# A change to a kernel

A Trainium2 kernel in raw Bass. Each change is traced through the code before it is run; then its result is given, and at the end why.

## The inputs

From the reference program:

~~~python
D_MODEL = 1024
BATCH = 1
SEQ = 512
DEPTH = 2
N_MEM = 256
NORM_EPS = 1e-6
A_HEAD_DIM = 64
A_WIDTH = D_MODEL // 2
A_HEADS = A_WIDTH // A_HEAD_DIM
A_DECAY_LORA = 64
A_ICLR_LORA = 64
A_GATE_LORA = 128
A_COLS = 3 * A_WIDTH + A_DECAY_LORA + A_ICLR_LORA + A_GATE_LORA
A_GN_EPS = 64e-5
B_HEAD_DIM = 64
B_WIDTH = D_MODEL // 2
B_HEADS = B_WIDTH // B_HEAD_DIM
B_COLS = 4 * B_WIDTH
RET_CHUNK = 128
ROPE_BASE = 10000.0
HYB_COLS = A_COLS + B_COLS
C_HEAD_DIM = 64
C_V_DIM = 2 * C_HEAD_DIM
C_HEADS = D_MODEL // C_V_DIM
Q_BLOCK = 128
REL_BUCKETS = 32
REL_MAX_DIST = 128
X_HEADS = 4
X_HEAD_DIM = D_MODEL // X_HEADS
D_FF = 4 * D_MODEL
N_EVEN = (DEPTH + 1) // 2
N_ODD = DEPTH // 2
MEM_LEN = 256
EPS = 1e-6
NEG_INF = -1e30
FORCE_SCORE = 1e4
POOL_WIDTH = D_MODEL // 2
POOL_WINDOWS = (2, 4, 8, 16)
POOL_GROUPS = len(POOL_WINDOWS)
POOL_GROUP_DIM = POOL_WIDTH // POOL_GROUPS
DN_WIDTH = D_MODEL - POOL_WIDTH
DN_HEAD_DIM = 128
DN_HEADS = DN_WIDTH // DN_HEAD_DIM
def setup_inputs(seed=0):
    out = dict(first_inputs(seed))
    for name, value in second_inputs(seed + 1).items():
        if name != "x":
            out[name + "_2"] = value
    return out
def setup_inputs(seed=0):
    import zlib
    import numpy as np
    out = dict(_drawn_inputs(seed))
    spreads = {}
    factors = {'mem_norm_w': 8.0,
     'norm_cross_w': 8.0,
     'rwkv_w2': 5.689,
     'rwkv_ln_w': 6.351,
     'rwkv_ln_b': 4.937,
     'ret_ln_w': 5.169,
     'diff_lq1': 5.17,
     'diff_lq2': 8.0,
     'diff_ln_w': 6.114,
     'a_o_norm_2': 3.269,
     'c_ln_2': 3.265,
     'c_pe_k_2': 8.0,
     'c_pe_v_2': 2.906,
     'xa_ln_2': 8.0,
     'xa_mem_ln_2': 6.455}
    for name, (base, spread) in spreads.items():
        noise = np.random.default_rng([zlib.crc32(name.encode()), seed]).standard_normal(out[name].shape)
        drawn = base * np.exp(spread * noise) if base else spread * noise
        out[name] = jnp.asarray(drawn.astype(out[name].dtype))
    for name, factor in factors.items():
        out[name] = (out[name] * factor).astype(out[name].dtype)
    return out
~~~

## The kernel

This version passes the check below. Parts that the changes do not touch are left out, as marked.

~~~python
from contextlib import ExitStack, contextmanager
from functools import partial
import math
import numpy as np
import concourse.bass as bass
from concourse import mybir
F32 = mybir.dt.float32
F32R = mybir.dt.float32r
ACT = mybir.ActivationFunctionType
ALU = mybir.AluOpType
AX = mybir.AxisListType
P = 128
# ... lines 13 to 15 left out
KD = D // P
NT = T // P
NM = M // P
FF = 4 * D
# ... lines 20 to 27 left out
NSA_HEADS, NSA_GROUPS, HD = 16, 4, 64
CMP_LEN, CMP_STRIDE = 32, 16
N_CMP = T // CMP_STRIDE - 1
# ... lines 31 to 37 left out
def mlp_blocks(w1, w2, layer):
    G = FF // 512
# ... lines 40 to 45 left out
def weight_plan():
    plan = {}
# ... lines 48 to 84 left out
    out, at = {}, 0
# ... lines 86 to 142 left out
class Signal:
    def __init__(self, sem):
        self.sem, self.total, self.base = sem, 0, 0
# ... lines 146 to 148 left out
    def at(self, n):
        return self.base + n
class Core:
    def __init__(self, nc, ctx, dram):
# ... lines 153 to 170 left out
        self.before = self.tri[:, 0, :]
# ... lines 172 to 185 left out
    def v(self, name, col=0):
        at = self.vec_at[name][0] + col
        return self.vec[:, at:at + 1]
    @contextmanager
    def memory(self, side="left"):
        with ExitStack() as ctx:
            def sb(name, shape, dt=F32):
                self.uses[name] = self.uses.get(name, 0) + 1
                name = name if self.uses[name] == 1 else f"{name}_{self.uses[name]}"
                return ctx.enter_context(self.nc.sbuf_tensor(name, shape, dt, side=side))
# ... lines 196 to 210 left out
    def close_chain(self):
        self.block = None
        self.chain.close()
    def link(self, eng, ins, done):
        ins.then_inc(done.sem, done.up())
        eng.wait_ge(done.sem, done.total)
    def load_block(self, sp, b, source=None, width=None, at=None):
# ... lines 218 to 244 left out
class Tables:
    def __init__(self, c, signal, *loads):
        self.c, self.loads = c, loads
        self.landed = c.begin(signal)
# ... lines 249 to 251 left out
    def wait(self, eng):
        eng.wait_ge(self.landed.sem, self.landed.at(16 * len(self.loads)))
def linear(c, name, x_hi, x_lo, n_tok, forms, act_evac=None, dve_evac=None, norm=None, side=None, tables=None, beside=None, start=None):
# ... lines 255 to 257 left out
        w = width // KD
        n = w // P if form == "T" else n_tok // P
        shapes.append((form, w, tile, n))
        tile += n
# ... lines 262 to 271 stand in the diff
        parts = [range(KD * i // n, KD * (i + 1) // n) for i in range(n)]
        pe_side = {n: side.sums, n + 1: side.spread_roots}
        act_side = {n: side.roots.root}
        dve_side = {n: side.roots.refine}
        for i, part in enumerate(parts):
            act_side[i], act_side[n + 1 + i] = partial(side.squares, part), partial(side.hi_parts, part)
            dve_side[i], dve_side[n + 1 + i] = partial(side.add_squares, part), partial(side.apply, part)
    late = norm and norm.late
    with c.stage("linear_tile_taken", "linear_tile_scaled") as (block, taken, scaled):
        if beside:
            beside.tiles_taken = taken
        if norm:
            norm.emit(block, None if blocks[0][0] else blocks[0])
        if side:
            @block.sync
            def _(sp):
                side.load(sp)
            @block.gpsimd
            def _(pool):
                side.lo_parts(pool)
        @block.sync
        def _(sp):
            if start:
                start.sp(sp)
            if tables:
                tables.issue(sp)
            for i, b in enumerate(blocks):
                c.load_ahead(sp, b[0] + 1 + RAW)
                if beside:
                    beside.sp(sp, i)
        @block.tensor
        def _(pe):
            for i, ((b, _, _), (form, w, t0, n)) in enumerate(zip(blocks, shapes)):
# ... lines 305 to 307 left out
                for j in range(n):
# ... lines 309 to 320 left out
                    if start and t < 4:
                        start.pe_bank(pe, t)
                    for n_m, (a, x) in enumerate(products):
                        if start and t == 0 and n_m % 3 == 0:
                            start.pe_input(pe, n_m // 3)
                        if norm and t == 0 and n_m % 3 == 0:
                            norm.parts.wait_hi(pe, n_m // 3)
                        elif norm and t == 0 and n_m % 3 == 2:
                            norm.parts.wait_lo(pe, n_m // 3)
                        mm = pe.matmul(out, a, x, start=n_m == 0, stop=n_m == len(products) - 1)
# ... lines 331 to 336 stand in the diff
                    beside.pe(pe, i)
        def scale(dve, t, j, form, w):
            dve.wait_ge(c.tile_done.sem, first_tile + t + 1)
            dve.wait_ge(norm.row_ready.sem, norm.row_ready.at(1))
# ... lines 341 to 345 left out
        def work(eng, split, evac, side_steps, late_steps, scale, beside_step, start_step=None):
            for i, (form, w, t0, n) in enumerate(shapes):
                following = blocks[i][0] + 1
                if following < len(c.blocks) and not (late and i == 1):
                    split(eng, following, c.blocks[following][2])
                if late and i == 0:
                    if start_step:
                        start_step(eng)
                    late_steps[0](eng)
                    split(eng, following + 1, c.blocks[following + 1][2])
                    late_steps[1](eng)
                if side and side.plan and i in side_steps:
                    side_steps[i](eng)
                scale_first = late and scale and evac and i == len(shapes) - 1
                for t in range(t0, t0 + n) if scale_first else ():
                    scale(eng, t, t - t0, form, w)
                for t in range(t0, t0 + n):
                    if late and scale and not scale_first:
                        scale(eng, t, t - t0, form, w)
                    if evac:
                        if late:
                            eng.wait_ge(scaled.sem, scaled.at(t + 1))
                        else:
                            eng.wait_ge(c.tile_done.sem, first_tile + t + 1)
                        evac(eng, t, c.ps[:, t % 4, :], taken)
                if i in side_steps and not side.plan:
                    side_steps[i](eng)
                if beside_step:
                    beside_step(eng, i)
# ... lines 375 to 382 left out
class InverseRoots:
    def __init__(self, c, sums, dim, eps, col):
        self.c, self.sums, self.dim, self.eps = c, sums, dim, eps
        self.var, self.std, self.r, self.half, self.rstd = (col[:, i, :] for i in range(5))
        self.summed, self.var_ready, self.root_ready, self.step, self.ready = \
            (c.begin(n) for n in ("sum_ready", "var_ready", "root_ready", "root_step", "rstd_ready"))
# ... lines 389 to 400 left out
class TokenRoots:
    def __init__(self, c, name, sums, dim, eps, col, turn=0):
        self.c, self.sums, self.dim, self.eps, self.turn = c, sums, dim, eps, turn
        self.var, self.std, self.r, self.half, self.rstd = col
        open_signal = c.counter if turn else c.begin
        self.var_ready, self.root_ready, self.step = (open_signal(f"{name}_{part}") for part in ("var_ready", "root_ready", "root_step"))
    def variance(self, dve):
        dve.tensor_scalar(self.var, self.sums, 1.0 / self.dim, self.eps, ALU.mult, ALU.add).then_inc(self.var_ready.sem, self.var_ready.up())
# ... lines 409 to 418 left out
class Parts:
    def __init__(self, c, src, weight, hi, lo, name="x"):
        self.c, self.src, self.weight, self.hi, self.lo = c, src, weight, hi, lo
        self.hi_ready, self.lo_ready = c.begin(f"{name}_hi_ready"), c.begin(f"{name}_lo_ready")
# ... lines 423 to 432 left out
        ins.then_inc(self.lo_ready.sem, self.lo_ready.up())
    def wait_hi(self, pe, k):
        pe.wait_ge(self.hi_ready.sem, self.hi_ready.at(k + 1))
# ... lines 436 to 442 stand in the diff
        super().__init__(c, c.hT, weight, sb("t_x_hi", [P, KD, T], F32R), sb("t_x_lo", [P, KD, T], F32R))
# ... lines 444 to 450 stand in the diff
            sb = self.scope.__enter__()
            self.room = sb("a_x_hi", [P, KD, T], F32R), sb("a_x_lo", [P, KD, T], F32R), sb("a_both", [P, KD])
        else:
            self.scope, self.room = place.scope, place.room
        hi, lo, self.both = self.room
        self.pair = pair
        super().__init__(c, c.hT, (lambda k: self.both[:, k:k + 1]) if pair else weight, hi, lo, "next_x" if place else "x")
        self.both_ready = c.begin("faded")
# ... lines 459 to 466 left out
class Squares:
    def __init__(self, c):
        self.c, self.scope = c, c.memory("right")
        self.room = self.scope.__enter__()("a_square", [P, 3, T])
        self.total = self.room[:, 0, :]
        self.made, self.added = c.begin("square_ready"), c.begin("square_added")
# ... lines 473 to 483 left out
class Added:
    def __init__(self, c, ahead):
        self.c, self.ahead = c, ahead
# ... lines 487 to 493 left out
    def sp(self, sp, i):
        pass
# ... lines 496 to 499 left out
    def act(self, act, i):
        added = self.tiles_taken
        for t in (2 * i, 2 * i + 1):
            if t < Ahead.EARLY:
                act.wait_ge(added.sem, added.at(t + 1))
                self.ahead.hi_part(act, t)
                self.ahead.squares.square(act, t)
class Norm:
    POOL, plan = 3, None
    def __init__(self, c, src, n_tok, weight, out_hi, out_lo, buf, col, source=None, row=None, ahead=None):
        self.late, self.row, self.ahead = row is not None, row, ahead
        self.c, self.src, self.weight, self.hi, self.lo, self.buf, self.source = c, src, weight, out_hi, out_lo, buf, source
        self.n_tok, self.col, self.tiles_taken = n_tok, col, None
# ... lines 513 to 534 left out
    def sums(self, pe, added=KD - 1):
# ... lines 536 to 539 left out
    def spread_roots(self, pe):
# ... lines 541 to 544 left out
    def lo_part(self, eng, k, done):
        eng.wait_ge(self.hi_ready.sem, self.hi_ready.at(k + 1))
        eng.tensor_tensor(self.lo[:, k, :], self.buf[:, k, 0:self.n_tok], self.hi[:, k, :].bitcast(F32), ALU.subtract).then_inc(done.sem, done.up())
# ... lines 548 to 574 left out
    def late_products(self, pe, t):
        if t == 1:
            pe.wait_ge(self.c.tables.sem, 48)
            self.sums(pe)
        elif t == 2:
            self.spread_roots(pe)
# ... lines 581 to 602 left out
            self.opening(dve)
    def emit_parts(self, block, first):
        c, done = self.c, self.ahead.EARLY if self.ahead else 0
        @block.scalar
# ... lines 607 to 612 stand in the diff
        def _(dve):
            for k in range(done, KD):
                self.parts.lo_part(dve, k)
    def emit_whole(self, block):
# ... lines 617 to 631 left out
        def _(pe):
            self.sums(pe)
            self.spread_roots(pe)
# ... lines 635 to 638 left out
class SquaredNorm(Norm):
    def __init__(self, c, ahead, col, row):
        super().__init__(c, c.hT, T, None, ahead.hi, ahead.lo, ahead.squares.room, col, row=row, ahead=ahead)
        self.tiles_taken = c.counter("linear_tile_taken")
# ... lines 643 to 648 left out
    def late_products(self, pe, t):
        if t == 0:
            self.sums(pe, 1)
        elif t == 1:
            self.spread_roots(pe)
class FinalNorm:
    def __init__(self, c, norm, weight, sum_taken, taken, out):
        self.c, self.norm, self.weight, self.taken, self.out = c, norm, weight, taken, out
        self.sum_taken = lambda k: sum_taken.at(taken + k + 1)
        self.residual = sum_taken
        self.squared, self.added, self.summed, self.spread, self.applied, self.stored = \
            (c.begin(n) for n in ("kk_ready", "kk_summed", "mean_ready", "spread", "normed", "out_stored"))
        col = norm.col
        self.roots = TokenRoots(c, "ret", c.ps[:, 0, 0:NT], D, EPS, [col[:, i, :] for i in range(5)])
    def place(self, k):
        return self.norm.buf[:, 1 + (k - 1) % 2 if k else 0, :]
    def square(self, act, k):
        act.wait_ge(self.residual.sem, self.sum_taken(k))
# ... lines 667 to 700 left out
class DoubleNorm(Norm):
    def __init__(self, c, n_tok, first_weight, ahead, buf, buf2, col, row, row1):
        super().__init__(c, c.hT, n_tok, None, ahead.hi, ahead.lo, buf, col, row=row, ahead=ahead)
        self.first_weight, self.buf2, self.row1 = first_weight, buf2, row1
        n = n_tok // P
        self.r12, self.ratio = col[:, 11, 0:n], col[:, 12, 0:n]
        self.cols = [[col[:, 5 * m + i, 0:n] for i in range(5)] for m in range(2)]
# ... lines 708 to 759 left out
class Split:
    late = False
    def __init__(self, c, src, hi, lo):
        self.c, self.src, self.hi, self.lo = c, src, hi, lo
# ... lines 764 to 773 left out
HT = T // 2
FIRST, SECOND = slice(0, HT), slice(HT, T)
class MixedTokens:
    def __init__(self, c, x_hi, x_lo, sb, scratch):
        self.c, self.x = c, scratch
        self.t_hi, self.t_lo = ([sb(f"mlp_t_{part}{i}", [P, 4, HT], F32R)[:, :, :] for i in range(3)] for part in ("hi", "lo"))
        self.scaled, self.made, self.hi_ready, self.lo_ready = (c.begin(n) for n in ("scaled", "tokens_mixed", "mixed_hi_ready", "mixed_lo_ready"))
        low, high = slice(0, 4), slice(4, 8)
        self.t1, self.t3, self.t2, self.t4 = (scratch[:, k, q] for k, q in ((low, FIRST), (low, SECOND), (high, SECOND), (high, FIRST)))
        self.kept = [self.t1, self.t3, self.t2, self.t4]
        self.parts = [*zip(self.t_hi, self.t_lo), (x_hi[:, low, SECOND], x_lo[:, low, SECOND])]
        plain = lambda k, q: (x_hi[:, k, q], x_lo[:, k, q])
        self.operands = {"b11": plain(low, FIRST), "b21": plain(high, FIRST), "b22": plain(high, SECOND),
                         "t1": self.parts[0], "t3": self.parts[1], "t2": self.parts[2], "t4": self.parts[3]}
    def scale(self, act, tiles, weight):
        for k in tiles:
# ... lines 790 to 802 left out
        self.mix(dve, self.t4, self.t4, self.t2)
    def hi_part(self, act, n):
        act.wait_ge(self.made.sem, self.made.at(n + 1))
        act.activation(self.parts[n][0], self.kept[n], ACT.Copy).then_inc(self.hi_ready.sem, self.hi_ready.up())
# ... lines 807 to 813 stand in the diff
    tile0 = c.tile_done.total
    ends = [2, 4]
    for g in range(G - 1):
        ends += [ends[-1] + n for n in (5, 7, 11, 15)]
# ... lines 818 to 821 left out
    with c.memory() as sb:
        x_hi, x_lo = c.ahead.hi, c.ahead.lo
        norm = SquaredNorm(c, c.ahead, sb("norm_col", [P, 5, NT]), sb("norm_row", [P, T])[:, :])
# ... lines 825 to 829 left out
        sums = [sb("mlp_sum", [P, 2, HT])[:, :, :], room[:, 4:6, FIRST], room[:, 6:8, FIRST]]
        stream = c.dram["weights"][off0:off0 + len(blocks) * P * BW].rearrange("(b p w) -> b p w", p=P, w=BW)
        with c.stage("relu_ready", "u_ready", "u_hi_ready", "u_lo_ready", "sum_taken", "step_hi_made", "step_lo_made", "weights_mixed",
                     "copied", "products_added") as \
                (block, relu_ready, u_ready, u_hi_ready, u_lo_ready, sum_taken, step_hi, step_lo, weights_mixed, copied, added):
            norm.emit(block)
            mixed = MixedTokens(c, x_hi, x_lo, sb, room)
            ahead = Ahead(c, *following, place=c.ahead) if following else None
            ending = FinalNorm(c, norm, *final[:1], sum_taken, 8 * (G - 1), *final[1:]) if final else None
# ... lines 839 to 850 left out
            def groups(eng, group, counts):
# ... lines 852 to 866 left out
            def weights_landed(eng, at, n):
                b = b0 + n(1)
                eng.wait_ge(c.landed[b % RAW].sem, at(lambda g: 16 * ((b0 + n(g)) // RAW + 1)))
            @block.scalar
            def _(act):
# ... lines 872 to 935 left out
                for n in range(2):
                    if n == 1 and b0 + 4 * G < len(c.blocks):
                        c.make_hi(act, b0 + 4 * G, c.blocks[b0 + 4 * G][2])
                    if ahead:
                        if n == 0:
                            ahead.wait_combined(act)
                        for k in ((0, 1, 2), (3, 4, 5, 6))[n]:
                            act.wait_ge(sum_taken.sem, sum_taken.at(8 * (G - 1) + k + 1))
# ... lines 944 to 949 left out
            def _(dve):
# ... lines 951 to 985 left out
                def sum_part(at, t, ends_at):
                    dve.wait_ge(c.tile_done.sem, at(lambda g: tile0 + ends_at(g) + t + 1))
                    dve.tensor_tensor(c.hT[:, t, :], c.hT[:, t, :], c.ps[:, 4 + t % 4, :], ALU.add).then_inc(sum_taken.sem, 1)
# ... lines 989 to 1073 left out
            def _(pe):
# ... lines 1075 to 1122 left out
                def back(g, at, n, before):
                    for j in range(2):
# ... lines 1125 to 1127 left out
                        for i in range(4):
                            if j:
                                pe.wait_ge(sum_taken.sem, at(lambda g: sum_taken.at(8 * g + i + 1)))
                            elif before:
                                pe.wait_ge(sum_taken.sem, at(lambda g: sum_taken.at(8 * g - 4 + i + 1)))
# ... lines 1133 to 1144 left out
                back(G - 1, lambda f: f(G - 1), lambda g: 4 * g + 2, True)
                if ending:
                    ending.finish_pe(pe, lambda pe: pe.wait_ge(added.sem, added.at(7 * (G - 1))))
            if ending:
# ... lines 1149 to 1158 stand in the diff
    def evac(act, t, psum, done):
        act.activation(dst[:, t, :], psum[:, 0:dst.shape[2]], ACT.Copy, scale=scale).then_inc(done.sem, done.up())
    return evac
class QuarterNorm(Norm):
    def __init__(self, c, weight, buf, col):
        super().__init__(c, c.hT, T, weight, None, None, buf, col)
        low, high = slice(0, 4), slice(4, 8)
        self.x11, self.x12, self.x21, self.x22 = (buf[:, k, q] for k, q in ((low, FIRST), (low, SECOND), (high, FIRST), (high, SECOND)))
# ... lines 1167 to 1183 left out
    def sp(self, sp, i):
        pass
    def pe(self, pe, i):
        pass
    def act(self, act, i):
        for t in (2 * i, 2 * i + 1):
            act.wait_ge(self.tiles_taken.sem, self.tiles_taken.at(t + 1))
            self.squares((t,), act)
    def dve(self, dve, i):
# ... lines 1193 to 1199 stand in the diff
               5: self.mix_others, 6: partial(self.lo_quarters, (3, 4)), 7: partial(self.lo_quarters, (5,))}
        return pe, act, dve
    def lo_parts(self, pool):
        pass
    def normalise(self, dve, tiles):
        dve.wait_ge(self.spread.sem, self.spread.at(1))
        for k in tiles:
# ... lines 1207 to 1240 left out
def linear_by_quarters(c, name, quarters, out, tiles_taken, kv_tiles):
# ... lines 1242 to 1250 left out
    first_product, sums = quarters.x12[:, 0:2, :], [quarters.x12[:, 2:4, :], quarters.x21[:, 0:2, :], quarters.x21[:, 2:4, :]]
    with c.stage("step_hi_made", "step_lo_made", "weights_mixed", "copied", "products_added") as (block, step_hi, step_lo, weights_mixed, copied, added):
# ... lines 1253 to 1261 left out
        def landed(eng, b):
            eng.wait_ge(c.landed[b % RAW].sem, 16 * (b // RAW + 1))
# ... lines 1264 to 1271 left out
        def _(act):
# ... lines 1273 to 1285 left out
            for n in range(units):
# ... lines 1287 to 1296 left out
                following = tops[n] + 2
# ... lines 1298 to 1300 left out
        def _(dve):
# ... lines 1302 to 1329 left out
            for n in range(units):
# ... lines 1331 to 1351 left out
                following = tops[n] + 2
# ... lines 1353 to 1385 left out
def output_and_cross(c, sb, out_name, y, cross):
# ... lines 1387 to 1417 left out
    c.ahead = Ahead(c, mlp_weight)
    c.ahead.squares = Squares(c)
    added = Added(c, c.ahead)
    linear(c, name + "_o", x_hi, x_lo, T, ["T"] * 4, dve_evac=added.evac, beside=added, start=o_ready)
class MemoryReady:
    def __init__(self, c, norm):
        self.norm, self.taken = norm, c.counter("linear_tile_taken")
        self.tiles = self.taken.total
        self.hi, self.lo_pool, self.lo_dve = norm.hi_ready.total, norm.lo_pool.total, norm.lo_dve.total
    def parts(self, eng):
        eng.wait_ge(self.norm.hi_ready.sem, self.hi)
        eng.wait_ge(self.norm.lo_pool.sem, self.lo_pool)
        eng.wait_ge(self.norm.lo_dve.sem, self.lo_dve)
    def pe_bank(self, pe, t):
        pe.wait_ge(self.taken.sem, self.tiles - 3 + t)
    def sp(self, sp):
        pass
    def pe_input(self, pe, k):
        if k == 0:
            self.parts(pe)
    def act(self, act):
        self.parts(act)
        act.wait_ge(self.taken.sem, self.tiles)
class HeadsReady:
    def __init__(self, exp_ready, turned_taken, o_lo_ready, last):
        self.exp_ready, self.turned_taken, self.o_lo_ready, self.last = exp_ready, turned_taken, o_lo_ready, last
    def pe_bank(self, pe, t):
        if t < 2:
            pe.wait_ge(self.exp_ready.sem, self.exp_ready.at(self.last + t))
        else:
            pe.wait_ge(self.turned_taken.sem, self.turned_taken.at(self.last + t - 2))
    def sp(self, sp):
        pass
    def pe_input(self, pe, k):
# ... lines 1452 to 1457 stand in the diff
    def wait(self, eng):
        eng.wait_ge(self.gated.sem, self.gated.at(4))
    def sp(self, sp):
        self.wait(sp)
    def act(self, act):
        self.wait(act)
    def pe_bank(self, pe, t):
        pass
    def pe_input(self, pe, k):
        pass
# ... lines 1468 to 1477 left out
        S = lambda n: c.ps[:, n % 2, :].rearrange("p (i m) -> p i m", m=M)
# ... lines 1479 to 1576 left out
def head_norm(c, y, n, heads, dim, eps, buf, center=False, gain=None, gate=None, out=None, early=None):
# ... lines 1578 to 1580 left out
    with c.memory() as sb, c.stage("mean_ready", "centered", "square_ready", "rstd_spread", "norm_ready", "gated") as \
# ... lines 1582 to 1629 left out
        def _(dve):
            roots.refine(dve)
            for j in range(n):
# ... lines 1633 to 1635 left out
                if gain:
                    ins = dve.scalar_tensor_tensor(y[:, j, :], y[:, j, :], gain(j), c.ps[:, 4 + j % 4, :], ALU.mult, ALU.mult)
# ... lines 1638 to 1643 left out
def diff_mixer(c, cross):
    H, lam_init = 8, 0.8 - 0.6 * math.exp(-0.3)
    with c.memory() as sb:
        o = sb("d_o", [P, H, T])
        gain = sb("d_gain", [P, 1])
        with c.memory() as sb2:
            qT, kT = sb2("d_qT", [P, H, T]), sb2("d_kT", [P, H, T])
            v = sb2("d_v", [P, NT, D])
            bias = sb2("d_bias", [P, H, T])
            neg_lam = sb2("d_neg_lam", [P, 1])
# ... lines 1654 to 1659 left out
                    b, i = divmod(t - 16, NT)
                    ins = act.activation(v[:, i, 256 * b:256 * b + 256], psum[:, 0:256], ACT.Copy)
                ins.then_inc(done.sem, done.up())
            with c.memory() as sb3:
# ... lines 1664 to 1670 stand in the diff
class DiffTables:
    FLIPS = 7
    def __init__(self, c, sb, bias, neg_lam, gain, H, lam_init):
        self.c, self.bias, self.neg_lam, self.gain, self.H, self.lam_init = c, bias, neg_lam, gain, H, lam_init
        self.bucket, self.table, self.rows, self.flip = sb("d_bucket", [33, T + P]), sb("d_table", [33, H]), sb("d_rows", [H, T + P]), sb("d_flip", [P, P])
        self.lam4 = sb("d_lam4", [P, 4, HD])
        self.lam_dot, self.lam_exp = sb("d_lam_dot", [P, 2]), sb("d_lam_exp", [P, 2])
        self.row_set, self.table_landed, self.rows_ready, self.rows_copied, self.rows_stored, self.bias_landed, self.flipped, self.taken_act, \
            self.taken_dve, self.lam_prod, self.lam_dot_ready, self.lam_exp_ready, self.lam_ready = \
            (c.begin(n) for n in ("mask_row_set", "table_landed", "rows_ready", "rows_copied", "rows_stored", "bias_landed", "bias_flipped",
                                  "bias_taken_act", "bias_taken_dve", "lam_prod_ready", "lam_dot_ready", "lam_exp_ready", "lam_ready"))
    def sp(self, sp, i):
# ... lines 1683 to 1689 left out
        elif i == 4:
# ... lines 1691 to 1694 left out
            sp.dma_start(self.bias[:, :, :], mirrored).then_inc(self.bias_landed.sem, self.bias_landed.up(16))
    def pe(self, pe, i):
# ... lines 1697 to 1702 left out
        elif i >= self.FLIPS and 2 * (i - self.FLIPS) < self.H:
# ... lines 1704 to 1710 left out
            for n in range(2):
                pe.matmul(c.ps[:, 6 + n, :], self.flip[:, :], self.bias[:, h + n, :], start=True, stop=True).then_inc(self.flipped.sem, self.flipped.up())
    def act(self, act, i):
        c = self.c
        if i == 2:
            for n in range(2):
                act.wait_ge(self.rows_ready.sem, self.rows_ready.at(n + 1))
                act.activation(self.rows[:, 320 * n:320 * n + 320], c.ps[0:self.H, 6 + n, 0:320], ACT.Copy).then_inc(self.rows_copied.sem, self.rows_copied.up())
        elif i == 4:
            act.wait_ge(self.lam_dot_ready.sem, self.lam_dot_ready.at(1))
            act.activation(self.lam_exp[:, :], self.lam_dot[:, :], ACT.Exp).then_inc(self.lam_exp_ready.sem, self.lam_exp_ready.up())
        elif i >= self.FLIPS and 2 * (i - self.FLIPS) < self.H:
            h = 2 * (i - self.FLIPS)
            act.wait_ge(self.flipped.sem, self.flipped.at(h + 1))
            act.activation(self.bias[:, h, :], c.ps[:, 6, :], ACT.Copy).then_inc(self.taken_act.sem, self.taken_act.up())
    def dve(self, dve, i):
        c = self.c
        if i == 0:
            dve.memset(self.table[32:33, :], MASKED).then_inc(self.row_set.sem, self.row_set.up())
            dve.tensor_scalar(self.gain[:, :], c.v("diff_ln_w"), 1.0 - self.lam_init, None, ALU.mult).then_inc(self.lam_ready.sem, self.lam_ready.up())
# ... lines 1731 to 1738 left out
        elif i >= self.FLIPS and 2 * (i - self.FLIPS) < self.H:
            h = 2 * (i - self.FLIPS) + 1
            dve.wait_ge(self.flipped.sem, self.flipped.at(h + 1))
            dve.tensor_copy(self.bias[:, h, :], c.ps[:, 7, :]).then_inc(self.taken_dve.sem, self.taken_dve.up())
def diff_core(c, sb, qT, kT, v, y, bias, neg_lam, gain, H):
# ... lines 1744 to 1751 left out
    sums, col = sb("d_sums", [P, NT * H]), sb("d_col", [P, 5, NT * H])
    by_head = lambda ap: ap.rearrange("p (h e) -> p h e", e=P)
    BATCHES = (slice(0, 3 * H), slice(3 * H, 4 * H))
    with c.stage("scores_ready", "logits_ready", "exp_ready", "inv_ready", "ratio_ready", "attn_ready", "turned",
# ... lines 1756 to 1814 left out
        def _(act):
# ... lines 1816 to 1838 left out
            def take_back(m):
                dst, src = back(m)
                act.wait_ge(turned_back.sem, turned_back.at(m + 1))
                act.activation(dst, src, ACT.Copy, scale=gain[:, :]).then_inc(back_act.sem, back_act.up())
# ... lines 1843 to 1860 left out
        def _(dve):
# ... lines 1862 to 1886 left out
            def take_back(m):
                dst, src = back(m)
                dve.wait_ge(turned_back.sem, turned_back.at(m + 1))
                dve.tensor_scalar(dst, src, gain[:, :], None, ALU.mult).then_inc(back_dve.sem, back_dve.up())
# ... lines 1891 to 2016 left out
class RwkvKeys:
    def __init__(self, c, sb, sh, a, kk, lw, cum, e, f, lora, rest, chunk_decay, mixed, tables):
        self.c, self.sh, self.k, self.gd, self.a, self.kk, self.lw, self.cum, self.e, self.f = c, sh, sh[:, 4:8, :], sh[:, 13, :], a, kk, lw, cum, e, f
        self.lora, self.rest, self.chunk_decay, self.mixed, self.tables = lora, rest, chunk_decay, mixed, tables
        self.pick, self.spreads = sb("r_head_pick", [P, 4, 8]), sb("r_head_spread", [8, 4, P])
        self.head_tables = Tables(c, "head_tables_landed", (self.pick[:, :, :], "head_pick"), (self.spreads[:, :, :], "head_spread"))
        self.var, self.std, self.root0, self.half = (e[0:8, n, :] for n in range(4))
        self.inv = self.std
        self.tanh, self.lora_done, self.sigmoid, self.squared, self.summed, self.var_ready, self.root, self.step, self.inv_ready, self.spread, \
            self.factor, self.exp_ready = \
            (c.begin(n) for n in ("tanh_ready", "lora_done", "sigmoid_ready", "kk_ready", "kk_summed", "kk_var_ready", "kk_root_ready", "step",
                                  "inv_ready", "spread", "gained", "exp_ready"))
    def sp(self, sp, i):
        if i == 0:
            self.head_tables.issue(sp)
    def pe(self, pe, i):
        c = self.c
        if i in (1, 2):
            if i == 1:
                self.tables.wait(pe)
                pe.wait_ge(c.tables.sem, 48)
# ... lines 2038 to 2046 left out
        elif i == 3:
            self.head_tables.wait(pe)
# ... lines 2049 to 2057 left out
    def act(self, act, i):
# ... lines 2059 to 2064 left out
        elif i in (1, 2):
            for n, j in enumerate((2 * i - 2, 2 * i - 1)):
                act.wait_ge(self.lora_done.sem, self.lora_done.at(2 * j + 2))
                act.activation(self.lw[:, j, :], c.ps[:, 4 + 2 * n, :], ACT.Sigmoid, bias=c.v("rwkv_w0", j)).then_inc(sigmoid.sem, sigmoid.up())
                act.activation(self.a[:, j, :], c.ps[:, 5 + 2 * n, :], ACT.Sigmoid, bias=c.v("rwkv_a0", j)).then_inc(sigmoid.sem, sigmoid.up())
# ... lines 2070 to 2087 left out
    def dve(self, dve, i):
        c, step, exp_ready = self.c, self.step, self.exp_ready
        if i == 2:
            dve.wait_ge(c.tables.sem, 48)
# ... lines 2092 to 2115 left out
def rwkv_mixer(c, y):
    y_a = y[:, 0:4, :]
    with c.memory() as sb:
        sh = sb("r_sh", [P, 14, T])
        lora, g2 = sb("r_lora", [P, HALF]), sb("r_g2", [P, HALF])
        tables = Tables(c, "lora_landed", (lora[:, :], "rwkv_lora"), (g2[:, :], "rwkv_g2"))
# ... lines 2122 to 2127 left out
        with c.memory() as sb2:
            x_hi, x_lo = sb2("r_x_hi", [P, KD, T], F32R), sb2("r_x_lo", [P, KD, T], F32R)
            PAD = 2
# ... lines 2131 to 2245 left out
def rwkv_chunks(c, sb, r, k, a, kk, tok_a, tok_b, tok_k, tok_v, chunk_decay, work, spare, free):
    H = 8
# ... lines 2248 to 2393 left out
class Rotary:
    def __init__(self, c, tables, q, k, rotary, swap, xi, zeta, other, kz, qx):
        self.c, self.tables, self.q, self.k, self.rotary, self.swap, self.xi, self.zeta = c, tables, q, k, rotary, swap, xi, zeta
        self.other, self.kz, self.qx = other, kz, qx
        self.swapped, self.part, self.rotated, self.turned, self.kz_ready = (c.begin(n) for n in ("swapped", "sin_part", "rotated", "turned", "kz_ready"))
    def sp(self, sp, i):
        pass
    def act(self, act, i):
        pass
    def pe(self, pe, i):
        c, taken = self.c, self.c.signals["linear_tile_taken"]
        if i == 2:
            self.tables.wait(pe)
# ... lines 2407 to 2426 left out
    def dve(self, dve, i):
        if i == 2:
            self.tables.wait(dve)
# ... lines 2430 to 2438 left out
def retention_mixer(c, y_b, early, gate_done):
    H = 8
    with c.memory() as sb:
# ... lines 2442 to 2444 left out
        tables = Tables(c, "ret_tables_landed", (rotary[:, :, :], "rotary"), (swap[:, :], "swap"), (dmat[:, :, :], "ret_dmat"),
# ... lines 2446 to 2470 left out
        sums, col = sb("t_sums", [P, NT, H]), sb("t_col", [P, NT, 5, H])
# ... lines 2472 to 2474 left out
        with c.stage("scores_done", "weighted", "update_done", "faded", "state_ready", "state_set", "o_done", "square_ready", "sum_ready", "normed", "turned", "gated") as \
# ... lines 2476 to 2535 left out
            def _(dve):
# ... lines 2537 to 2557 left out
                def sum_squares(p):
                    dve.wait_ge(square_ready.sem, square_ready.at(p + 1))
                    dve.tensor_reduce(sums[:, p, :], by_head(square[:, p % 2, :]), AX.X, ALU.add).then_inc(summed.sem, summed.up())
# ... lines 2561 to 2584 left out
class Pooling:
    PAD = 16
    def __init__(self, c, y_pool, u, s1, s2, inv, edge, w, norm):
        self.c, self.x, self.u, self.s1, self.s2, self.inv, self.edge, self.w, self.norm = c, y_pool, u, s1, s2, inv, edge, w, norm
        self.tables = Tables(c, "nsa_tables_landed", (inv[:, :, :], "pool_inv"), (w[:, :, :], "pool_w"))
        self.step, self.x_ready, self.done, self.scaled = (c.begin(n) for n in ("step", "x_ready", "y_done", "scaled"))
    def sp(self, sp, i):
        if i == 1:
            self.tables.issue(sp)
    def pe(self, pe, i):
        if i == 5:
            self.tables.wait(pe)
# ... lines 2597 to 2599 left out
    def act(self, act, i):
        if i == 6:
            for g in range(4):
                act.wait_ge(self.done.sem, self.done.at(g + 1))
                act.activation(self.x[:, g, :], self.c.ps[:, 4 + g, :], ACT.Copy, scale=self.c.v("a_pool_scale_2", g)).then_inc(self.scaled.sem, self.scaled.up())
    def dve(self, dve, i):
# ... lines 2606 to 2616 left out
        if i == 4:
            self.tables.wait(dve)
# ... lines 2619 to 2626 left out
def pool_delta_mixer(c, y):
    H, W = 4, 4
    y_dn = y[:, 4:8, :]
    with c.memory() as sb:
# ... lines 2631 to 2634 left out
        with c.memory() as sb2:
            x_hi, x_lo = c.ahead.hi, c.ahead.lo
            RING, PAD = 3, Pooling.PAD
            pad = sb2("g_pad", [P, RING, W - 1 + T])
            u, sums = sb2("p_u", [P, 4, PAD + T]), sb2("p_sums", [P, 2 * 4 * (PAD + T)])
# ... lines 2640 to 2676 left out
            linear(c, "pool_delta", x_hi, x_lo, T, ["T"] * 11, act_evac=evac, dve_evac=convolve, norm=norm,
                   beside=Pooling(c, y[:, 0:4, :], u, s1, s2, inv, edge, pool_w, norm))
# ... lines 2679 to 2707 left out
def delta_prepare(c, sb, ab, q, k, v, d, d_beta, tok_w, tok_v, tok_k, chunk_decay, carry, q_root):
    H, N = 4, T // CH
# ... lines 2710 to 2722 left out
    with c.stage("tables_landed", "act_step", "step", "square_ready", "sum_ready", "spread", "norm_ready", "turned", "turned_taken", "cols_done", "copied",
# ... lines 2724 to 2781 left out
        def _(act):
# ... lines 2783 to 2789 left out
            act.activation(soft[:, :], soft[:, :], ACT.Ln, bias=1.0).then_inc(act_step.sem, act_step.up())
# ... lines 2791 to 2840 left out
def delta_chunks(c, sb, work, q, tT, attnT, u0, wT, tok_w, tok_v, tok_k, chunk_decay, carry, q_root, o_buf, gate, y):
    H = 4
# ... lines 2843 to 2872 left out
    square, sums, col = sb("g_square", [P, 2, 2, P]), sb("g_sums", [P, 2 * T // CH]), sb("g_o_col", [P, 5, 2 * T // CH])
# ... lines 2874 to 2884 left out
        at = lambda hh: slice(P * hh, P * hh + P)
# ... lines 2886 to 2994 left out
def nsa_mixer(c, cross):
    with c.memory() as sb:
        q = sb("n_q", [P, 8, T])
        with c.memory() as sb2:
            kvc = sb2("n_kvc", [P, NSA_GROUPS + 1, T])
            ks, kw = sb2("n_ks", [P, NSA_GROUPS, T]), sb2("n_kw", [P, NSA_GROUPS, T])
            vs, vw = sb2("n_vs", [P, NT, 256]), sb2("n_vw", [P, NT, 256])
            gates, gates_by_token = sb2("n_gates", [P, NT, 48]), sb2("n_gates_by_token", [48, T])
            ckT, cv = sb2("n_ckT", [P, NSA_GROUPS * N_CMP]), sb2("n_cv", [P, 256])
            half = (slice(0, 64), slice(64, 128))
            w1, w2, any_key, dist = sb2("n_w1", [P, CMP_LEN, P]), sb2("n_w2", [P, 2, HD]), sb2("n_any", [P, NT]), sb2("n_dist", [P, T])
            inv_slope = sb2("n_inv_slope", [P, NSA_HEADS // 2])
            tables = Tables(c, "nsa_tables_landed", (w1[:, :, :], "cmp_w1"), (w2[:, :, :], "cmp_w2"), (any_key[:, :], "cmp_any"),
                            (dist[:, :], "neg_dist"), (inv_slope[:, :], "nsa_inv_slope"), (kvc[:, NSA_GROUPS, 0:CMP_LEN], "cmp_pe"))
            with c.stage("rows_cleared") as (block, cleared):
# ... lines 3010 to 3015 stand in the diff
                    for s in range(2):
                        ins = act.activation(kvc[half[kind], 2 * pair + s, :], psum[half[s], :], ACT.Copy)
                elif t < 12:
                    ins = act.activation(q[:, t - 4, :], psum, ACT.Copy, scale=HD ** -0.5)
                elif t == 12:
                    ins = act.activation(gates_by_token[:, :], psum[0:48, :], ACT.Sigmoid)
# ... lines 3022 to 3029 left out
                ins.then_inc(done.sem, done.up())
            cprobT = w1[:, :, :].rearrange("p (j l) d -> p j (l d)", j=NSA_HEADS // 2)
            with c.memory() as sb3:
# ... lines 3033 to 3039 stand in the diff
            nsa_core(c, sb2, q, ks, kw, vs, vw, gates, cprobT, cv, slots, dist, inv_slope)
        output_and_cross(c, sb, "c_out", q, cross)
class Compressed:
    def __init__(self, c, sb, tables, w1, w2, any_key, kvc, q, gates, gates_by_token, ckT, cv, cprobT):
        self.c, self.tables, self.w1, self.w2, self.any_key, self.kvc, self.q = c, tables, w1, w2, any_key, kvc, q
        self.gates, self.gates_by_token, self.ckT, self.cv, self.cprobT = gates, gates_by_token, ckT, cv, cprobT
# ... lines 3046 to 3057 left out
    def sp(self, sp, i):
        if i == 0:
            self.bias_table.issue(sp)
    def pe(self, pe, i):
        c, n, taken = self.c, self.n, self.tiles_taken
        if i == 2:
            self.tables.wait(pe)
            pe.wait_ge(taken.sem, taken.at(4))
            for l in range(CMP_LEN):
                for b in range(2):
                    rows = slice(64 * b, 64 * b + 64)
                    mm = pe.matmul(c.ps[:, 4 + b, 0:n + N_CMP].rearrange("p (g c) -> p g c", c=N_CMP), self.w1[rows, l, :],
                                   self.kvc[rows, :, l:l + CMP_STRIDE * (N_CMP - 1) + 1:CMP_STRIDE], start=l == 0, stop=l == CMP_LEN - 1)
                    if l == CMP_LEN - 1:
                        mm.then_inc(self.hidden_done.sem, self.hidden_done.up())
        elif i == 3:
            pe.wait_ge(self.hidden_ready.sem, self.hidden_ready.at(2))
            for s in range(2):
                pe.matmul(c.ps[64 * s:64 * s + 64, 6, 0:n], self.w2[:, 0, :], self.hidden[:, 0, :], start=True, stop=True)
# ... lines 3077 to 3098 left out
        elif i in (8, 9):
# ... lines 3100 to 3116 left out
    def act(self, act, i):
# ... lines 3118 to 3124 left out
        elif i == 3:
            act.wait_ge(self.cmp_done.sem, self.cmp_done.at(1))
            act.activation(self.ckT[:, :], c.ps[:, 6, 0:n], ACT.Copy).then_inc(self.cmp_taken.sem, self.cmp_taken.up())
            for s in range(2):
                rows = slice(64 * s, 64 * s + N_CMP)
                act.activation(self.cv[rows, :], c.ps[rows, 7, 0:256], ACT.Copy).then_inc(self.cmp_taken.sem, self.cmp_taken.up())
# ... lines 3131 to 3135 left out
        elif i in (8, 9):
# ... lines 3137 to 3140 left out
    def dve(self, dve, i):
# ... lines 3142 to 3145 left out
        elif i == 6:
            self.bias_table.wait(dve)
# ... lines 3148 to 3173 left out
        elif i in (8, 9):
# ... lines 3175 to 3178 left out
def nsa_core(c, sb, q, ks, kw, vs, vw, gates, cprobT, cv, slots, dist, inv_slope):
# ... lines 3180 to 3185 left out
    at = lambda s, m: slice(2 * m + s, 2 * m + s + 1)
    with c.stage("q_scaled", "scores_ready", "logits_ready", "exp_ready", "inv_ready", "probs_ready", "turned",
# ... lines 3188 to 3249 left out
        def take_turned(eng, n, parity, taken):
            for y, (s, m) in enumerate(pieces):
                if y % 2 == parity:
                    piece, w = 4 * n + y, P * (units[n][1] + 1)
                    eng.wait_ge(turned.sem, turned.at(piece + 1))
                    if n >= 2:
                        eng.wait_ge(o_ready.sem, o_ready.at(n - 1))
# ... lines 3257 to 3317 left out
def program(nc, dram, stop=99):
    with ExitStack() as ctx:
        c = Core(nc, ctx, dram)
        c.source, c.tables = c.begin("source_landed"), c.begin("tables_landed")
        landed = c.tables
# ... lines 3323 to 3332 left out
        def cross(l, mem_name, mem_weight, mem_at, weight, at, mlp_weight):
            return l, mem_name, lambda k: c.v(mem_weight, mem_at + k), lambda k: c.v(weight, at + k), lambda k: c.v(mlp_weight, at + k)
        def vectors(name):
            at, n = c.vec_at[name]
# ... lines 3337 to 3347 stand in the diff
        for step in steps[stop] if isinstance(stop, slice) else steps[:stop]:
            step()
def pack_weights(inputs):
    parts = []
# ... lines 3352 to 3367 left out
def pack_inputs(inputs):
    tiles = lambda a: np.ascontiguousarray(a[0].T.reshape(KD, P, -1).transpose(1, 0, 2))
# ... lines 3370 to 3372 left out
    arrays["x"] = tiles(inputs["x"])
    arrays["mem"] = tiles(inputs["mem"])
    arrays["mem_2"] = tiles(inputs["mem_2"])
# ... lines 3376 to 3382 left out
    w1 = [inputs[n][0].reshape(CMP_LEN, HD, P).transpose(1, 0, 2) for n in ("c_w1_k_2", "c_w1_v_2")]
    arrays["cmp_w1"] = np.concatenate(w1)
# ... lines 3385 to 3387 left out
def build(nc, shapes, stop=99):
    dram = {}
    for name, shape in shapes.items():
        dram[name] = nc.dram_tensor(f"in_{name}", shape, F32, kind="ExternalInput").ap()
    dram["bias_rows"] = nc.dram_tensor("bias_rows", (8, T + P), F32, kind="Internal").ap()
    dram["out"] = nc.dram_tensor("out_h", (P, KD, T), F32, kind="ExternalOutput").ap()
# ... lines 3394 to 3403 left out
~~~

## The check

Each version is built for the chip and then run in the instruction-level simulator with its race detector on. The run must end, and the outputs must be finite and agree with the reference within bounds. A version can fail by a data race, a semaphore race, a deadlock, NaN or inf, wrong values, a read of memory that it has not written, or a refusal by the build. The simulator fills memory that was never written with NaN and refuses most reads of bytes that still belong to an earlier tile.

## Change 1, to the kernel above

~~~diff
--- before.py
+++ after.py
@@ -262,10 +262,10 @@
     first_tile = c.tile_done.total
     for _, _, t0, n in shapes:
         c.tiles_end.append(first_tile + t0 + n)
-    pe_side, act_side, dve_side = {}, {}, {}
+    pe_side, pe_tiles, act_side, dve_side = {}, {}, {}, {}
     if side and side.plan:
         side.start()
-        pe_side, act_side, dve_side = side.plan()
+        pe_tiles, act_side, dve_side = side.plan()
     elif side:
         side.start()
         n = (len(blocks) - 2) // 2
@@ -331,6 +331,8 @@
                     mm.then_inc(c.tile_done.sem, c.tile_done.up())
                     if late:
                         norm.late_products(pe, t)
+                    if t in pe_tiles:
+                        pe_tiles[t](pe)
                 if i in pe_side:
                     pe_side[i](pe)
                 if beside:
@@ -436,7 +438,7 @@
     def wait_lo(self, pe, k):
         pe.wait_ge(self.lo_ready.sem, self.lo_ready.at(k + 1))
 class EarlyParts(Parts):
-    EARLY = KD
+    EARLY, source_done = KD, None
     def __init__(self, c, weight):
         self.scope = c.memory("right")
         sb = self.scope.__enter__()
@@ -444,7 +446,7 @@
     def close(self):
         self.scope.__exit__(None, None, None)
 class Ahead(Parts):
-    EARLY = KD - 1
+    EARLY, source_done = KD - 1, None
     def __init__(self, c, weight, pair=None, place=None):
         if place is None:
             self.scope = c.memory("right")
@@ -607,6 +609,8 @@
         def _(act):
             if self.tiles_taken:
                 act.wait_ge(self.tiles_taken.sem, self.tiles_taken.at(KD))
+            elif self.ahead and self.ahead.source_done:
+                self.ahead.source_done.act(act)
             for k in range(done, KD):
                 self.parts.hi_part(act, k)
         @block.vector
@@ -807,7 +811,7 @@
     def lo_part(self, dve, n):
         dve.wait_ge(self.hi_ready.sem, self.hi_ready.at(n + 1))
         dve.tensor_tensor(self.parts[n][1], self.kept[n], self.parts[n][0].bitcast(F32), ALU.subtract).then_inc(self.lo_ready.sem, self.lo_ready.up())
-def mlp(c, name, following=None, final=None):
+def mlp(c, name, following=None, final=None, chained=False):
     G = FF // 512
     blocks = c.where[name]
     b0, off0, _ = blocks[0]
@@ -1149,10 +1153,13 @@
                 @block.sync
                 def _(sp):
                     ending.finish_sp(sp)
-    c.close_chain()
+    if not chained:
+        c.close_chain()
     c.ahead.squares.close()
     if following:
         c.ahead = ahead
+        if chained:
+            c.ahead.source_done = PerceptronDone(sum_taken, 8 * G)
     else:
         c.ahead.close()
 def tile_evac(dst, scale=1.0):
@@ -1193,7 +1200,7 @@
         if i:
             self.add_squares((2 * i - 2, 2 * i - 1), dve)
     def plan(self):
-        pe = {0: self.sums, 1: self.spread_roots}
+        pe = {2: self.sums, 4: self.spread_roots}
         act = {1: self.roots.root, 3: partial(self.hi_quarters, (0,)), 4: partial(self.hi_quarters, (1, 2)), 6: partial(self.hi_quarters, (3, 4)),
                7: partial(self.hi_quarters, (5,))}
         dve = {0: partial(self.add_squares, (6, 7)), 1: self.roots.refine, 2: self.first_tiles, 3: self.second_tiles, 4: self.mix_first,
@@ -1452,6 +1459,22 @@
         pe.wait_ge(self.o_lo_ready.sem, self.o_lo_ready.at(2 * (k // 2) + 2))
     def act(self, act):
         pass
+class PerceptronDone:
+    def __init__(self, sum_taken, tiles):
+        self.sum_taken, self.tiles, self.cleared = sum_taken, sum_taken.at(tiles), None
+    def wait(self, eng):
+        eng.wait_ge(self.sum_taken.sem, self.tiles)
+    def sp(self, sp):
+        self.wait(sp)
+        if self.cleared:
+            sp.wait_ge(self.cleared.sem, self.cleared.at(1))
+    def act(self, act):
+        self.wait(act)
+    def pe_bank(self, pe, t):
+        if t == 1:
+            self.wait(pe)
+    def pe_input(self, pe, k):
+        pass
 class GateDone:
     def __init__(self, gated):
         self.gated = gated
@@ -1664,7 +1687,8 @@
                 x_hi, x_lo = c.ahead.hi, c.ahead.lo
                 linear(c, "diff", x_hi, x_lo, T, ["T"] * 8 + ["N"] * 4, act_evac=evac,
                        norm=Norm(c, c.hT, T, None, x_hi, x_lo, o, sb3("norm_col", [P, 5, NT]), row=sb3("norm_row", [P, T])[:, :], ahead=c.ahead),
-                       beside=DiffTables(c, sb3, bias, neg_lam, gain, H, lam_init))
+                       beside=DiffTables(c, sb3, bias, neg_lam, gain, H, lam_init), start=c.ahead.source_done)
+            c.close_chain()
             c.ahead.close()
             diff_core(c, sb2, qT, kT, v, o, bias, neg_lam, gain, H)
         output_and_cross(c, sb, "diff_out", o, cross)
@@ -3010,6 +3034,7 @@
                 @block.vector
                 def _(dve):
                     dve.memset(kvc[:, NSA_GROUPS, :], 0.0).then_inc(cleared.sem, cleared.up())
+            c.ahead.source_done.cleared = cleared
             def evac(act, t, psum, done):
                 if t < 4:
                     kind, pair = divmod(t, 2)
@@ -3033,7 +3058,8 @@
                 x_hi, x_lo = c.ahead.hi, c.ahead.lo
                 linear(c, "nsa", x_hi, x_lo, T, ["T"] * 8 + ["N"] + ["T"] + ["N"], act_evac=evac, tables=tables,
                        norm=Norm(c, c.hT, T, None, x_hi, x_lo, q, sb3("norm_col", [P, 5, NT]), row=sb3("norm_row", [P, T])[:, :], ahead=c.ahead),
-                       beside=Compressed(c, sb3, tables, w1, w2, any_key, kvc, q, gates, gates_by_token, ckT, cv, cprobT))
+                       beside=Compressed(c, sb3, tables, w1, w2, any_key, kvc, q, gates, gates_by_token, ckT, cv, cprobT), start=c.ahead.source_done)
+            c.close_chain()
             c.ahead.close()
             extra = sb2("n_slots", [P, 15, T])
             slots = [kvc[:, n, :] for n in range(5)] + [extra[:, n, :] for n in range(15)]
@@ -3337,11 +3363,11 @@
             return c.vec[:, at:at + n]
         steps = [
             lambda: hybrid(c, rwkv_retention_mixer, "hyb_out", cross(0, "mem", "mem_norm_w", 0, "norm_cross_w", 0, "norm_mlp_w")),
-            lambda: mlp(c, "mlp0", (lambda k: c.v("norm_mix_w", KD + k),)),
+            lambda: mlp(c, "mlp0", (lambda k: c.v("norm_mix_w", KD + k),), chained=True),
             lambda: diff_mixer(c, cross(1, "mem", "mem_norm_w", 0, "norm_cross_w", KD, "norm_mlp_w")),
             lambda: mlp(c, "mlp1", (None, (vectors("final_norm_w"), vectors("a_ln_2")))),
             lambda: hybrid(c, pool_delta_mixer, "a_out", cross(2, "mem_2", "xa_mem_ln_2", 0, "xa_ln_2", 0, "ff_ln_2")),
-            lambda: mlp(c, "mlp2", (lambda k: c.v("c_ln_2", k),)),
+            lambda: mlp(c, "mlp2", (lambda k: c.v("c_ln_2", k),), chained=True),
             lambda: nsa_mixer(c, cross(3, "mem_2", "xa_mem_ln_2", KD, "xa_ln_2", KD, "ff_ln_2")),
             lambda: mlp(c, "mlp3", final=(lambda k: c.v("final_ln_2", k), dram["out"])),
         ]
~~~

### Trace

1. The hunks, in order.
- `linear`: a new dict `pe_tiles`. A side with a `plan` now places its PE steps by tile `t`, and `pe_side` stays empty for it.
- `linear`, PE loop: `pe_tiles[t](pe)` after each tile's matmuls.
- `EarlyParts`, `Ahead`: class attribute `source_done = None`.
- `emit_parts`: ACT calls `source_done.act` before `hi_part(7)`.
- `mlp`: a `chained` flag skips `close_chain` and stores `PerceptronDone(sum_taken, 8 * G)`.
- `QuarterNorm.plan`: keys `{0, 1}` (blocks) become `{2, 4}` (tiles).
- `PerceptronDone`: SP, ACT and PE waits, with an optional `cleared`.
- `diff_mixer`, `nsa_mixer`: `start=c.ahead.source_done`, and `close_chain` after the linear. NSA also sets `cleared`.
- `steps`: `mlp0` and `mlp2` become chained.

2. Does moving the side's PE steps create a cycle? `Added.act` visits `(2 * i, 2 * i + 1)` and `["T"] * 4` makes eight tiles, so a block holds two tiles. `sums` moves from after tile 1 to after tile 2, and `spread_roots` from after tile 3 to after tile 4.
- i=0: DVE splits block 1, then runs `add_squares((6, 7))`. ACT splits block 1 and can evacuate tiles 0 and 1.
- i=1: both engines split block 2 before their side steps, because `split(eng, following, ...)` stands above `side_steps[i](eng)`. ACT then runs `root` and DVE runs `refine`.
- PE: tile 2 needs block 1, already split. `sums` follows and needs only the additions of i=0. Tile 3 needs nothing from `root`. Tile 4 needs block 2, already split, and bank 0, freed by the evacuation of tile 0. `spread_roots` follows.
- i=2: both engines split block 3. If that reuses the place of block 1, the slot needs tile 3, which precedes `spread_roots`. DVE's `first_tiles` then waits for the spread after tile 4, and PE needs no DVE side result of i=2 to reach it.
No cycle appears. The PSUM banks of `Norm.sums` are in omitted lines. The late norm issues the inherited `sums` between tiles 1 and 2, while banks 0 to 3 rotate, which fits a bank outside the rotation.

3. Is the target of `PerceptronDone` right? `FF = 4096`, so `G = 8` and the target is `at(64)`. `sum_part` increments once per tile, and the waits use `at(8 * g + i + 1)`. Group 0 gives 1 to 8, group 3 gives 25 to 32, and group 7 gives 57 to 64. `at` is `base + n` and the integer is taken in the constructor, so a later `begin` cannot shift it. The last increment belongs to `hT[:, 7, :]`.

4. Does the parts handoff hold without the block end? `Ahead` in `mlp` makes hi tiles 0 to 6: `((0, 1, 2), (3, 4, 5, 6))`. `emit_parts` starts at `done = 7`. ACT now waits for 64 and then makes tile 7. Previously the end of the block supplied that order, so this wait is needed and present. DVE's `lo_part(7)` waits `hi_ready.at(8)`. PE at tile 0 uses `wait_hi(pe, n_m // 3)` and `wait_lo`, for k from 0 to 7. How `Norm` binds `parts` is omitted, but `SquaredNorm` already takes an `Ahead` across two stages of one chain by the same calls.

5. PSUM: `pe_bank` waits only at `t == 1`. Can tile 0 overwrite bank 0 while it is being read? The last `mlp` readers of PSUM are `sum_part` on `4 + t % 4`. The up products must be consumed before `u`, and the last `back` needs the final `u` parts, so their readers precede PE's last matmuls. Tile 0 writes only bank 0. The first late product, `self.sums(pe)`, is issued after tile 1, and so behind the wait for 64. `beside.pe` likewise comes after tile 1. Banks 4 to 7 are therefore free by then. The exact up-product banks are in omitted lines, and the printed dependencies leave no open reader.

6. Freed SBUF: the buffers of `mlp` and `squares` are released while engines may still work, and `qT`, `bias`, `kvc`, `d_table` and others take their place.
- SP: `start.sp(sp)` is first in the linear's stream, before `tables.issue` and `beside.sp`.
- ACT: `norm.emit` comes first, with `source_done.act` at its head. Every later ACT write to new buffers follows.
- PE writes only PSUM.
- DVE has no explicit wait. Its new writes include `dve.memset(self.table[32:33, :], MASKED)` and the `kvc` memset. Before them DVE passed `dve.wait_ge(c.tile_done.sem, ...)` for the last back tile. The Trainium skill's TensorE page says matmuls complete in program order, so PE's reads of `u` and of the weights are finished. ACT's writes of the `u` parts precede those matmuls. ACT's remaining work writes `ahead` parts and split weights, not the released left buffers.
- `room`: its `sums` slices serve the up products, which are finished before the last `back`.

7. Same-engine DVE read of fresh data: does DVE read `hT[:, 7, :]` straight after writing it? The Trainium skill's VectorE page warns that DRAIN does not make this safe. `lo_part(7)` waits on `hi_ready`, which ACT raises only after `sum_taken` reached 64. That closes this read. The opening steps of `Norm` are not printed.

8. NSA table row: `dve.memset(kvc[:, NSA_GROUPS, :], 0.0)` is now in the same chain as the DMA of `cmp_pe` into columns 0 to 31. SP must not issue it early. `self.cleared` is set before `linear` is called, `PerceptronDone.sp` waits `cleared.at(1)`, and `start.sp(sp)` stands before `tables.issue(sp)`. PE reads row 4 only after `self.tables.wait(pe)`, which follows `cleared` transitively. ACT's evacuation touches slots 0 to 3 only. For diff, `cleared` is `None` and no such row exists.

9. Can the new waits deadlock? PE stops at tile 1 until 64. DVE reaches 64 from `back` tiles already issued by PE, so nothing from tile 1 is needed. SP stops until 64. `mlp` already consumed the next linear's first block through `c.make_hi(act, b0 + 4 * G, ...)`, so that block's load is issued inside `mlp`, ahead of the wait. ACT's `start_step` repeats a wait already met.

10. Other callers: `mlp1` is unchained, so `source_done` stays `None` and the `elif` skips. `mlp3` has no `following`. The `_o` linear still passes an object with `pe_bank`, `pe_input`, `sp` and `act`, and `PerceptronDone` has all four.

11. End of the chain: `c.close_chain()` now stands before `c.ahead.close()` and before `diff_core` or `n_slots`. The parts on the right are released only after the block ends.

12. Weighing: no fault is found on the printed lines. The riskiest new access is DVE's `kvc` memset over released `mlp` memory, closed by the last `tile_done` wait in `sum_part`. Its companion DMA is closed by `cleared.at(1)`. What remains uncertain is confined to omitted norm openings and bank choices. The forecast is a pass.

Verdict before the run: it passes the check (chance of passing: 80 in 100).

### Result

The version passed the check.

## Why change 1 passed

A near version failed with a data race:

~~~text
RaceCondition: Single-core race (core 0)
WRITE(n_kvc) without proper synchronization with prior op WRITE(n_kvc) which is DVE instruction #2340, but this WRITE is only synchronized with DVE instructions through #2339. The current op is SDMA packets on HWDGE queue of SP (qSPDynamicHW) engines 0,1,2,3,4,5,6,7,8,9,10,11,12,13,14,15 (#231 on engine 0).
Prior Instruction I-22568 : DVE Memset out=[dt.float32@n_kvc_set+2048:[[2560, 128], [1, 512]]] mode=Const constant=0  update:S[rows_cleared]++1
[cut]
~~~

From that version to this one:

~~~diff
--- before.py
+++ after.py
@@ -1462,9 +1462,11 @@
 class PerceptronDone:
     def __init__(self, sum_taken, tiles):
-        self.sum_taken, self.tiles = sum_taken, sum_taken.at(tiles)
+        self.sum_taken, self.tiles, self.cleared = sum_taken, sum_taken.at(tiles), None
     def wait(self, eng):
         eng.wait_ge(self.sum_taken.sem, self.tiles)
     def sp(self, sp):
         self.wait(sp)
+        if self.cleared:
+            sp.wait_ge(self.cleared.sem, self.cleared.at(1))
     def act(self, act):
         self.wait(act)
@@ -3033,4 +3035,5 @@
                 def _(dve):
                     dve.memset(kvc[:, NSA_GROUPS, :], 0.0).then_inc(cleared.sem, cleared.up())
+            c.ahead.source_done.cleared = cleared
             def evac(act, t, psum, done):
                 if t < 4:
~~~

The place most easily broken is row `NSA_GROUPS` of `kvc`. DVE clears it with `dve.memset(kvc[:, NSA_GROUPS, :], 0.0).then_inc(cleared.sem, cleared.up())`, and an SP DMA then loads `cmp_pe` into `kvc[:, NSA_GROUPS, 0:CMP_LEN]`. With `mlp2` `chained=True`, the chain that `mlp2` leaves open is closed only after the linear, so no `close_chain` orders the memset before `tables.issue(sp)`. How the old version ordered the pair is in the omitted lines of `stage`, since its `close_chain` stood before the memset.

In the near version `PerceptronDone.sp` waits only for `sum_taken`. The message shows that this orders the DMA after DVE instruction #2339 and not after #2340, the memset at `n_kvc_set+2048`. Row 4 of `kvc` spans elements 2048 to 2559 of the 2560, so the printed offset matches row 4 if it counts elements; counted in bytes it would be element 512. The memset's `update:S[rows_cleared]++1` and its 512-element run identify it either way.

This version sets `c.ahead.source_done.cleared = cleared` before `linear` is called. `start.sp(sp)` precedes `tables.issue(sp)`, so `sp.wait_ge(self.cleared.sem, self.cleared.at(1))` holds the DMA until the memset has completed. The deciding rule comes from the message, the checker's demand for synchronization between the two writes, and from the code. The skill overview agrees that engines are ordered only by semaphores.

On a chip. No chip run of this version is shown, and a pass in the simulator leaves that open.

The trace in hindsight. The forecast was right, and step 8 decided it: it found the memset and DMA pair and closed it with `cleared.at(1)`. Step 6 supplied the wait that protects DVE's writes over released memory.

Step 12 ranks the memset over released `mlp` memory as riskiest and calls the DMA a "companion"; the near version's run shows the DMA against the memset as the pair that broke.

Step 2 took its tile count from the `_o` linear, whose printed call passes no `side`; the keys of `QuarterNorm.plan` run to block 7, so its linear has at least eight blocks, and that call is not printed. Step 2 also rested on omitted bank lines and an assumed split-slot reuse, step 5 on the omitted up-product banks and `u` dependencies, step 6 partly on omitted DVE and ACT lines, and step 7 on the unprinted norm opening. The simulator pass settles these doubts for the checker only. The numbers recount: `G` = 8, target 64, eight tiles.

To carry over. When a chain is kept open across a stage that clears a buffer, check that the first DMA into the cleared bytes waits for an increment that covers the clear, such as the clear's own, and not only on an earlier increment from the same engine.
